# A change to a kernel

A Trainium2 kernel in Tile. Each change is traced through the code before it is run; then its result is given, and at the end why.

## The reference

~~~python
import numpy as np
def setup_inputs():
    return {
        "x": np.random.randn(8192, 8192).astype(np.float32),
    }
def reference(x: np.ndarray) -> np.ndarray:
    return np.var(x, axis=1)
import numpy as _np_drawn
_drawn = setup_inputs
def setup_inputs():
    _np_drawn.random.seed(267945924)
    return _drawn()
~~~

## The kernel

This version passes the check below.

~~~python
from contextlib import ExitStack
import concourse.bass as bass
import concourse.tile as tile
from concourse import bass_utils, mybir
from concourse.masks import make_identity
from concourse._compat import with_exitstack
@with_exitstack
def kernel_body(
    ctx: ExitStack,
    tc: tile.TileContext,
    x: bass.AP,
    out: bass.AP,
):
    nc = tc.nc
    P = 128
    n, m = x.shape
    FMAX = nc.vector.BN_STATS_FMAX
    assert m % FMAX == 0
    nsub = m // FMAX
    assert n % P == 0
    ntiles = n // P
    x_t = x.rearrange("(t p) (s f) -> t p s f", p=P, f=FMAX)
    out_t = out.rearrange("(t p) -> t p", p=P)
    data = ctx.enter_context(tc.tile_pool(name="data", bufs=4))
    stats = ctx.enter_context(tc.tile_pool(name="stats", bufs=8))
    singles = ctx.enter_context(tc.tile_pool(name="singles", bufs=1))
    psum = ctx.enter_context(tc.tile_pool(name="psum", bufs=1, space=bass.MemoryType.PSUM))
    outp = ctx.enter_context(tc.tile_pool(name="outp", bufs=1))
    var_all = singles.tile([P, ntiles], mybir.dt.float32)
    ident = singles.tile([P, P], mybir.dt.float32)
    make_identity(nc, ident)
    dma_eng = [nc.sync, nc.scalar]
    CH = 2
    spc = nsub // CH
    xts = [None] * ntiles
    LOOK = 3
    def issue_dma(t):
        xt = data.tile([P, nsub, FMAX], mybir.dt.float32)
        for c in range(CH):
            lo = c * spc
            hi = lo + spc
            dma_eng[c % 2].dma_start(out=xt[:, lo:hi, :], in_=x_t[t, :, lo:hi, :])
        xts[t] = xt
    def compute(t):
        xt = xts[t]
        st = stats.tile([P, nsub, nc.vector.BN_STATS_DIM], mybir.dt.float32)
        for j in range(nsub):
            nc.vector.bn_stats(out=st[:, j, :], in_=xt[:, j, :])
        mv = stats.tile([P, nc.vector.BN_AGGR_DIM], mybir.dt.float32)
        nc.vector.bn_aggr(out=mv, in_=st)
        nc.gpsimd.tensor_copy(out=var_all[:, t : t + 1], in_=mv[:, 1:2])
    for t in range(ntiles):
        issue_dma(t)
        if t >= LOOK:
            compute(t - LOOK)
    for t in range(ntiles - LOOK, ntiles):
        compute(t)
    vp = psum.tile([ntiles, P], mybir.dt.float32)
    nc.tensor.transpose(vp, var_all, ident)
    vs = outp.tile([ntiles, P], mybir.dt.float32)
    nc.scalar.copy(vs, vp)
    nc.sync.dma_start(out=out_t, in_=vs)
_INS = ['x']
_OUTS = [((8192,), 'float32')]
def kernel(**inputs):
    import numpy as _np
    import concourse.bacc as _bacc
    import concourse.tile as _tile
    from concourse import mybir as _mybir
    from concourse.bass_utils import run_bass_kernel_spmd as _run
    nc = _bacc.Bacc("TRN2", target_bir_lowering=False, num_devices=1)
    arrays, args = {}, []
    for name in _INS:
        a = _np.ascontiguousarray(inputs[name])
        if a.dtype.kind in "iu":
            a = a.astype(_np.int64)
        arrays[f"in_{name}_dram"] = a
        args.append(nc.dram_tensor(f"in_{name}_dram", a.shape, _mybir.dt.from_np(a.dtype), kind="ExternalInput").ap())
    for i, (shape, dtype) in enumerate(_OUTS):
        dt = _mybir.dt.from_np(_np.dtype(dtype))
        args.append(nc.dram_tensor(f"out_{i}_dram", shape, dt, kind="ExternalOutput").ap())
    with _tile.TileContext(nc) as tc:
        kernel_body(tc, *args)
    r = _run(nc, [arrays], core_ids=[0])
    got = tuple(r.results[0][f"out_{i}_dram"] for i in range(len(_OUTS)))
    return got[0]
~~~

## The check

Each version is built for the chip and then run in the instruction-level simulator with its race detector on. The run must end, and the outputs must be finite and agree with the reference within bounds. A version can fail by a data race, a semaphore race, a deadlock, NaN or inf, wrong values, a read of memory that it has not written, or a refusal by the build. The simulator fills memory that was never written with NaN and refuses most reads of bytes that still belong to an earlier tile. Tile gives a tile its slot at its first write; tiles of one tag take their slots in the order in which the code first writes them, while other ready work may be reordered; a deadlock over slots is found when the kernel is built. The race detector takes semaphore waits and drains, with what follows from them, as order. Queue order serves between TensorE's matmuls and transposes, except in the row-tile case below; on another engine it does not order a compute instruction's write after an earlier compute instruction's read, whatever the distance. It also counts as data races, when nothing orders them, two engines on one PSUM bank and 32-partition quadrant, reads included; two matmuls from different row tiles of one tiling mode into one bank and quadrant; and two Pool instructions in which different Q7 cores both read or both write the same 16 partitions, the cores being counted from each operand's start partition. A wait on an engine's compute instruction covers its earlier compute instructions. Most reads of SBUF or PSUM bytes last written under another tensor's name are refused, padding included.

## Change 1, to the kernel above

~~~diff
--- before.py
+++ after.py
@@ -1,9 +1,19 @@
 from contextlib import ExitStack
 import concourse.bass as bass
 import concourse.tile as tile
-from concourse import bass_utils, mybir
+from concourse import mybir
 from concourse.masks import make_identity
 from concourse._compat import with_exitstack
+FP32 = mybir.dt.float32
+ACTF = mybir.ActivationFunctionType
+ALU = mybir.AluOpType
+class Counted:
+    def __init__(self, engine, sem):
+        self.engine, self.sem, self.n = engine, sem, 0
+    def mark(self, ins):
+        ins.then_inc(self.sem, 1)
+        self.n += 1
+        return (self.sem, self.n)
 @with_exitstack
 def kernel_body(
     ctx: ExitStack,
@@ -14,52 +24,172 @@
     nc = tc.nc
     P = 128
     n, m = x.shape
-    FMAX = nc.vector.BN_STATS_FMAX
-    assert m % FMAX == 0
-    nsub = m // FMAX
-    assert n % P == 0
-    ntiles = n // P
-    x_t = x.rearrange("(t p) (s f) -> t p s f", p=P, f=FMAX)
-    out_t = out.rearrange("(t p) -> t p", p=P)
-    data = ctx.enter_context(tc.tile_pool(name="data", bufs=4))
-    stats = ctx.enter_context(tc.tile_pool(name="stats", bufs=8))
-    singles = ctx.enter_context(tc.tile_pool(name="singles", bufs=1))
-    psum = ctx.enter_context(tc.tile_pool(name="psum", bufs=1, space=bass.MemoryType.PSUM))
-    outp = ctx.enter_context(tc.tile_pool(name="outp", bufs=1))
-    var_all = singles.tile([P, ntiles], mybir.dt.float32)
-    ident = singles.tile([P, P], mybir.dt.float32)
-    make_identity(nc, ident)
-    dma_eng = [nc.sync, nc.scalar]
-    CH = 2
-    spc = nsub // CH
-    xts = [None] * ntiles
-    LOOK = 3
-    def issue_dma(t):
-        xt = data.tile([P, nsub, FMAX], mybir.dt.float32)
-        for c in range(CH):
-            lo = c * spc
-            hi = lo + spc
-            dma_eng[c % 2].dma_start(out=xt[:, lo:hi, :], in_=x_t[t, :, lo:hi, :])
-        xts[t] = xt
-    def compute(t):
-        xt = xts[t]
-        st = stats.tile([P, nsub, nc.vector.BN_STATS_DIM], mybir.dt.float32)
-        for j in range(nsub):
-            nc.vector.bn_stats(out=st[:, j, :], in_=xt[:, j, :])
-        mv = stats.tile([P, nc.vector.BN_AGGR_DIM], mybir.dt.float32)
-        nc.vector.bn_aggr(out=mv, in_=st)
-        nc.gpsimd.tensor_copy(out=var_all[:, t : t + 1], in_=mv[:, 1:2])
-    for t in range(ntiles):
-        issue_dma(t)
-        if t >= LOOK:
-            compute(t - LOOK)
-    for t in range(ntiles - LOOK, ntiles):
-        compute(t)
-    vp = psum.tile([ntiles, P], mybir.dt.float32)
-    nc.tensor.transpose(vp, var_all, ident)
-    vs = outp.tile([ntiles, P], mybir.dt.float32)
-    nc.scalar.copy(vs, vp)
-    nc.sync.dma_start(out=out_t, in_=vs)
+    F = nc.vector.BN_STATS_FMAX
+    J = 2
+    NT = n // (P * J)
+    H = m // 2
+    SLOTS = 3
+    NA = 5120
+    x_t = x.rearrange("(t p j) f -> t p (j f)", p=P, j=J)
+    out_tj = out.rearrange("(t q) -> t q", q=P * J)
+    x_r = x.rearrange("(r p) f -> r p f", p=P)
+    out_r = out.rearrange("(r p) -> r p", p=P)
+    def sbuf(name, shape):
+        return nc.alloc_sbuf_tensor(name, shape, FP32).ap()
+    slots = [sbuf(f"slot{i}", [P, J * m]) for i in range(SLOTS)]
+    ssq = sbuf("ssq", [P, J, NT])
+    means = sbuf("means", [P, n // P])
+    mv = [sbuf(f"mv{j}", [P, 32]) for j in range(J)]
+    vl = [sbuf(f"vl{j}", [P, P]) for j in range(J)]
+    parts = sbuf("parts", [P, 2])
+    tmp = sbuf("tmp", [P, 9])
+    ident = sbuf("ident", [P, P])
+    vs = sbuf("vs", [NT - 1, P, J])
+    tail = [2048, 2048, 1024] + [F] * 5 + [F // 2] * 2
+    nb = len(tail) - 3
+    st = [sbuf("st0", [P, m // F * 6]), sbuf("st1", [P, nb * 6 + 3])]
+    pair = nc.alloc_psum_tensor("pair", [P, H], FP32).ap()
+    pairs = [pair, nc.alloc_sbuf_tensor("pair1", [P, H], mybir.dt.bfloat16).ap()]
+    vps = [pair[0 : NT - 1, H - (j + 1) * F : H - (j + 1) * F + P] for j in range(J)]
+    sem = tc.alloc_semaphore
+    V, A, G, T = (Counted(e, sem(f"done_{s}")) for e, s in
+                  ((nc.vector, "v"), (nc.scalar, "a"), (nc.gpsimd, "g"), (nc.tensor, "t")))
+    landed = [sem(f"landed{i}") for i in range(SLOTS)]
+    stored = sem("stored")
+    sp = nc.sync
+    def wait(engine, *marks):
+        for s, v in marks:
+            engine.wait_ge(s, v)
+    def row_sum(acc, src, scale, *marks, odd=0, at=0):
+        wait(nc.vector, *marks)
+        w = src.shape[1]
+        return V.mark(nc.vector.tensor_tensor_reduce(
+            out=pairs[odd][:, at : at + w // 2], in0=src[:, 0 : w // 2], in1=src[:, w // 2 : w],
+            scale=scale, scalar=0.0, op0=ALU.add, op1=ALU.add, accum_out=acc))
+    def row_sq(mean, src, acc, *marks):
+        wait(nc.scalar, *marks)
+        return A.mark(nc.scalar.activation(out=src, in_=src, func=ACTF.Square, bias=mean, scale=-1.0, accum_out=acc))
+    def piece(dst, src, *marks):
+        wait(sp, *marks)
+        s = sem(f"piece{len(pieces)}")
+        sp.dma_start(out=dst, in_=src).then_inc(s, 16)
+        pieces.append((s, 16))
+        return pieces[-1]
+    pieces = []
+    def rows_of(t):
+        return [slots[t % SLOTS][:, j * m : (j + 1) * m] for j in range(J)]
+    with tc.tile_critical(no_gpsimd_drain=True):
+        wait(nc.gpsimd, G.mark(nc.gpsimd.memset(ident, 0.0)))
+        make_identity(nc, ident, nomemset=True)
+        nc.gpsimd.memset(st[1][:, nb * 6 : nb * 6 + 1], float(NA))
+        for j in range(J):
+            nc.gpsimd.memset(mv[j], 0.0)
+        ready = G.mark(nc.gpsimd.memset(tmp, 0.0))
+        free = {}
+        for t in range(NT - 1):
+            last = t == NT - 2
+            rows = rows_of(t)
+            if last:
+                whole = slots[t % SLOTS]
+                got = [piece(whole[:, lo:hi], x_t[t, :, lo:hi], free[t - SLOTS])
+                       for lo, hi in ((0, m), (m, m + H), (m + H, 2 * m))]
+            else:
+                if t >= SLOTS:
+                    wait(sp, free[t - SLOTS])
+                sp.dma_start(out=slots[t % SLOTS], in_=x_t[t]).then_inc(landed[t % SLOTS], 16)
+                got = [(landed[t % SLOTS], 16 * (t // SLOTS + 1))]
+            for j in range(J):
+                c = t * J + j
+                mean = means[:, c : c + 1]
+                if last and j == J - 1:
+                    row_sum(parts[:, 0:1], rows[j][:, 0:H], 1.0 / m, ok, got[1], odd=1)
+                    ok = row_sum(parts[:, 1:2], rows[j][:, H:m], 1.0 / m, got[2])
+                    wait(nc.scalar, ok)
+                    ok = A.mark(nc.scalar.activation(out=mean, in_=parts[:, 0:1], func=ACTF.Identity,
+                                                     bias=parts[:, 1:2]))
+                else:
+                    ok = row_sum(mean, rows[j], 1.0 / m, got[0] if j == 0 else ok, odd=j)
+                free[t] = row_sq(mean, rows[j], ssq[:, j, t : t + 1], ok)
+        all_sq = free[NT - 2]
+        r = J * (NT - 1)
+        rows = rows_of(NT - 1)
+        got = []
+        for j, widths in enumerate(([2048] * 4, tail)):
+            lo = 0
+            for w in widths:
+                got.append(((lo, w), piece(rows[j][:, lo : lo + w], x_r[r + j, :, lo : lo + w],
+                                           *([free[NT - 1 - SLOTS]] if not got else []))))
+                lo += w
+        first, second = got[:4], got[4:]
+        def bn(j, i, lo, w, *marks):
+            wait(nc.vector, *marks)
+            return V.mark(nc.vector.bn_stats(out=st[j][:, i * 6 : i * 6 + 6], in_=rows[j][:, lo : lo + w]))
+        def line(j, ok):
+            wait(nc.vector, ok, ready)
+            ok = V.mark(nc.vector.bn_aggr(out=mv[j][:, 0:2], in_=st[j]))
+            wait(nc.vector, ok)
+            for b in range(0, P, 32):
+                ok = V.mark(nc.vector.transpose(vl[j][0:32, b : b + 32], mv[j][b : b + 32, :]))
+            return ok
+        def store(dst, src, *marks):
+            wait(sp, *marks)
+            sp.dma_start(out=dst, in_=src).then_inc(stored, 16)
+        i = 0
+        for (lo, w), ok in first:
+            for c in range(lo, lo + w, F):
+                ok = bn(0, i, c, F, ok) if c == lo else bn(0, i, c, F)
+                i += 1
+        line0 = line(0, ok)
+        k, s2, s3, m_a, d, e, q1, q2, q3 = [tmp[:, i : i + 1] for i in range(9)]
+        parts1 = [(rows[1][:, lo : lo + w], ok) for (lo, w), ok in second[:3]]
+        ok_k = row_sum(k, parts1[0][0], 1.0 / 2048, parts1[0][1])
+        row_sq(k, parts1[0][0], q1, ok_k)
+        ok2 = row_sum(s2, parts1[1][0], 1.0 / NA, parts1[1][1], at=1024)
+        row_sq(k, parts1[1][0], q2, ok2)
+        for j in range(J):
+            wait(nc.tensor, *([ready, all_sq] if j == 0 else []))
+            t_ok = T.mark(nc.tensor.transpose(vps[j], ssq[:, j, 0 : NT - 1], ident))
+            wait(nc.vector, t_ok)
+            vs_ok = V.mark(nc.vector.tensor_scalar(out=vs[:, :, j], in0=vps[j], scalar1=1.0 / m, scalar2=None,
+                                                   op0=ALU.mult))
+        ok3 = row_sum(s3, parts1[2][0], 1.0 / NA, parts1[2][1], at=2048)
+        sq3 = row_sq(k, parts1[2][0], q3, ok3)
+        g = nc.gpsimd
+        b = nb * 6
+        def small(ins, *marks):
+            return G.mark(ins)
+        wait(g, ok2)
+        ok = small(g.tensor_scalar(out=m_a, in0=k, scalar1=2048.0 / NA, scalar2=0.0, op0=ALU.mult, op1=ALU.add))
+        wait(g, ok)
+        ok = small(g.tensor_tensor(out=m_a, in0=m_a, in1=s2, op=ALU.add))
+        wait(g, ok, ok3)
+        ok = small(g.tensor_tensor(out=st[1][:, b + 1 : b + 2], in0=m_a, in1=s3, op=ALU.add))
+        wait(g, ok)
+        ok = small(g.tensor_tensor(out=d, in0=st[1][:, b + 1 : b + 2], in1=k, op=ALU.subtract))
+        wait(g, ok)
+        ok = small(g.tensor_tensor(out=e, in0=d, in1=d, op=ALU.mult))
+        wait(g, ok)
+        ok = small(g.tensor_scalar(out=e, in0=e, scalar1=float(NA), scalar2=0.0, op0=ALU.mult, op1=ALU.add))
+        wait(g, ok, sq3)
+        ok = small(g.tensor_tensor(out=q1, in0=q1, in1=e, op=ALU.subtract))
+        wait(g, ok)
+        ok = small(g.tensor_tensor(out=q2, in0=q2, in1=q1, op=ALU.add))
+        wait(g, ok)
+        g_ok = small(g.tensor_tensor(out=st[1][:, b + 2 : b + 3], in0=q3, in1=q2, op=ALU.add))
+        for i, ((lo, w), ok) in enumerate(second[3:]):
+            ok = bn(1, i, lo, w, ok)
+        wait(nc.vector, g_ok)
+        line1 = line(1, ok)
+        store(out_r[r : r + 1], vl[0][1:2, :], line0)
+        store(out_tj[0:16], vs[0:16], vs_ok)
+        store(out_tj[16 : NT - 1], vs[16 : NT - 1])
+        store(out_r[r + 1 : r + 2], vl[1][1:2, :], line1)
+    tc.close()
+    tc.compile()
+    end = nc.cur_bb.bb.instructions
+    first = next(i for i, ins in enumerate(end) if ins.engine == nc.gpsimd.engine)
+    nc.gpsimd.wait_ge(stored, 64)
+    end.insert(first, end.pop())
 _INS = ['x']
 _OUTS = [((8192,), 'float32')]
 def kernel(**inputs):
~~~

### Trace

1. The diff, hunk by hunk.
 - Imports and globals: drops `bass_utils`, adds `Counted`, whose `mark` increments a semaphore by 1 and returns the count to wait for.
 - Setup: the pools are replaced by fixed SBUF tensors (three slots, `ssq`, `means`, `mv`, `vl`, `parts`, `tmp`, `ident`, `vs`, `st`, bf16 `pair1`) and a PSUM `pair` over all banks; adds `V/A/G/T`, `landed`, `stored` and the piece semaphores.
 - Main loop: 31 tiles of 256 rows; VectorE sums, ScalarE squares.
 - Tail: 256 rows by `bn_stats`, partly by sums and squares; two transposes; four stores.
 - End: `tc.close()`, `tc.compile()`, and a moved wait on `stored`.

2. Space. NT = 8192/256 = 32, H = 4096. Slots: 3 x 65536 = 196608. `pair1` 8192; `ssq` 256; `means` 256; `mv` 256; `vl` 1024; `parts` 8; `tmp` 36; `ident` 512; `vs` 1024; `st0` 16*6*4 = 384; `st1` (7*6+3)*4 = 180. The total is 208736 bytes. The Trainium skill gives about 208 KiB usable, so about 4,100 bytes remain, and rounding fifteen small tensors does not use that. `pair` is 4096 fp32 = 16 KiB, exactly PSUM's eight banks.

3. Slot reuse. Is a slot overwritten while still being read? Tile 0 is loaded with `landed[0]` at 16; tile 3 waits `free[0]`, the mark of the j=1 square of tile 0. That square waits for its VectorE sum, and a wait covers earlier instructions, so both rows are finished. Tile 15 waits `free[12]` and its consumer waits 16*6 = 96. Tile 30 uses slot 0 and waits `free[27]`; tile 31 uses slot 1 and waits `free[28]`. The next DMA on a `landed` semaphore is issued only after the previous count was consumed, so no two DMAs share one in flight. Each piece has its own semaphore.

4. The throwaway output of `row_sum`. Can two VectorE writes to `pair` be unordered? At (t, j=0) only `got[0]` is waited for. The previous `pair` writer is (t-1, j=0), whose mark VectorE waited for at (t-1, j=1) through `ok`. For `pair1`, (t, 1) waits for the mark of (t, 0), a later count than (t-1, 1). At tile 30, the first half waits `ok` of (30, 0) and writes `pair1`; the second half writes `pair`, whose last writer is that same (30, 0). Closed. Output types: fp32 into PSUM is the 4-byte case, and both inputs are in SBUF at partition 0. The bf16 output goes to SBUF while `accum_out` stays fp32; the printed accumulators are all fp32.

5. ScalarE. `row_sq` overwrites `src` in place, after `wait(nc.scalar, *marks)` on the sum that read it. For the last row, the Identity activation adds the two `parts` after waiting for the second sum, which covers the first; the square then waits for its mark before using `mean` as bias. The result is (mean - x)^2 accumulated into its own `ssq` column.

6. The transposes. TensorE waits `ready` (identity) and `all_sq` (all of `ssq[:, :, 0:31]`). `vps[0]` starts at column 3584, bank 7; `vps[1]` at 3072, bank 6. Could VectorE be writing those banks? Its last full write of `pair` is (30, 0), before `all_sq`. The later sums write columns 0..1023, 1024..2047 and 2048..2559, banks 0 to 4. VectorE's read of bank 7 may overlap the second transpose in bank 6: different banks. Each read waits `t_ok`. Row t of the transpose holds partition p, stored at `vs[t, p, j]`, which matches row t*256 + 2p + j.

7. Tail, first 128 rows. Four pieces of 2048 give 16 chunks, i = 0..15, filling the 96 columns of `st0`. `line` waits for the last `bn_stats` and `ready`, aggregates to `mv[:, 0:2]`, waits again, and transposes four 32x32 blocks; columns 2..31 come from the memset. Row 1 of `vl` is the variance. `x_r[62]` begins at row 7936 = 31*256, matching `out_r[62]`.

8. Tail, second 128 rows. Widths 2048+2048+1024 = 5120 = `NA`; with 5*512 + 2*256 the total is 8192. Does `tmp`'s memset race with the VectorE write of `k`? `line(0, ...)` already put a wait on `ready` in VectorE's queue ahead of it. The ScalarE writes of `q1`..`q3` follow VectorE marks, so they are ordered too. GpSimd's `m_a` write follows `ok2`, hence also the memset.

9. The GpSimd chain. m_a = k*2048/NA + s2, plus s3, is the mean of 5120 elements; d is that mean minus k; q1+q2+q3 - NA*d*d is the sum of squared deviations. Every dependent instruction waits for its predecessor's mark; `ok3` precedes the use of `s3`, and `sq3` covers all three ScalarE accumulators. All operands are in SBUF and begin at partition 0, so each Q7 core stays on its own partitions. The triple (count, mean, M2) lands in columns 42..44; `bn_stats` writes 0..41. That `bn_aggr` takes count-weighted triples and a flat list is not printed; the Trainium skill does not say.

10. Circular waits? VectorE waits for TensorE, which needs the squares of tile 30, which need earlier VectorE sums. VectorE waits `g_ok` only after issuing `ok3`; `sq3` needs `ok3` and no later VectorE work. SP's store waits come after all its loads have been issued. No cycle appears among these.

11. Stores. The `vl` stores wait `line0` and `line1`; the second `vs` store stands behind `vs_ok` on SP. Four increments of 16 give 64, and the only wait on `stored` asks for all of them. Source `vs[0:16]` is [16, 128, 2] against destination [16, 256]: equal counts and order, though whether the builder accepts unequal shapes is not shown.

12. The ending. `end = nc.cur_bb.bb.instructions` is taken after the compile, and the wait is put before its first GpSimd instruction. If that block held the body, GpSimd would wait before the memset of `ident` and the run would deadlock. The printed lines do not show the block, nor how the outer `with` treats a closed context. `no_gpsimd_drain=True` leaves no GpSimd result unconsumed, since VectorE waits `g_ok`.

13. Weighing. No race, bad value or cycle follows from the printed body. The riskiest new access is the reuse of `pair`, across VectorE and then TensorE, closed by `wait(nc.tensor, *([ready, all_sq] if j == 0 else []))` and the alternation with `pair1`. What remains is builder acceptance of the shapes and the hand-edited ending. The forecast is a pass.

Verdict before the run: it passes the check (chance of passing: 75 in 100).

### Result

The version passed the check. It also gave the right result on a Trainium2 chip.

## Why change 1 passed

A near version failed with a data race:

~~~text
RaceCondition: Single-core race (core 0)
READ(ident) without proper synchronization with prior op WRITE(ident) which is Pool instruction #5, but this READ is only synchronized with Pool instructions through #4.
Prior Instruction I-57 :  PL Memset out=[dt.float32@ident_set:[[128, 128], [1, 128]]] mode=Const constant=0 
Current Instruction I-58 :  PL TensorScalarAffineSelect out=[dt.float32@ident_set:[[128, 128], [1, 128]]] in=[R[Pool_val_1065353216_59], dt.float32@ident_set:[[128, 128], [1, 128]]] base=0 pattern=[[-1, 128]] channel_multiplier=1 compare_op=AluOpType.not_equal fill_value=nan 
~~~

From that version to this one (the hunks that bear on the fault; one other is left out):

~~~diff
--- before.py
+++ after.py
@@ -50,4 +50,5 @@
     st = [sbuf("st0", [P, m // F * 6]), sbuf("st1", [P, nb * 6 + 3])]
     pair = nc.alloc_psum_tensor("pair", [P, H], FP32).ap()
+    pairs = [pair, nc.alloc_sbuf_tensor("pair1", [P, H], mybir.dt.bfloat16).ap()]
     vps = [pair[0 : NT - 1, H - (j + 1) * F : H - (j + 1) * F + P] for j in range(J)]
     sem = tc.alloc_semaphore
@@ -60,9 +61,9 @@
         for s, v in marks:
             engine.wait_ge(s, v)
-    def row_sum(acc, src, scale, *marks):
+    def row_sum(acc, src, scale, *marks, odd=0, at=0):
         wait(nc.vector, *marks)
         w = src.shape[1]
         return V.mark(nc.vector.tensor_tensor_reduce(
-            out=pair[:, 0 : w // 2], in0=src[:, 0 : w // 2], in1=src[:, w // 2 : w],
+            out=pairs[odd][:, at : at + w // 2], in0=src[:, 0 : w // 2], in1=src[:, w // 2 : w],
             scale=scale, scalar=0.0, op0=ALU.add, op1=ALU.add, accum_out=acc))
     def row_sq(mean, src, acc, *marks):
@@ -79,5 +80,6 @@
         return [slots[t % SLOTS][:, j * m : (j + 1) * m] for j in range(J)]
     with tc.tile_critical(no_gpsimd_drain=True):
-        make_identity(nc, ident)
+        wait(nc.gpsimd, G.mark(nc.gpsimd.memset(ident, 0.0)))
+        make_identity(nc, ident, nomemset=True)
         nc.gpsimd.memset(st[1][:, nb * 6 : nb * 6 + 1], float(NA))
         for j in range(J):
@@ -101,5 +103,5 @@
                 mean = means[:, c : c + 1]
                 if last and j == J - 1:
-                    row_sum(parts[:, 0:1], rows[j][:, 0:H], 1.0 / m, got[1])
+                    row_sum(parts[:, 0:1], rows[j][:, 0:H], 1.0 / m, ok, got[1], odd=1)
                     ok = row_sum(parts[:, 1:2], rows[j][:, H:m], 1.0 / m, got[2])
                     wait(nc.scalar, ok)
@@ -107,5 +109,5 @@
                                                      bias=parts[:, 1:2]))
                 else:
-                    ok = row_sum(mean, rows[j], 1.0 / m, *([got[0]] if j == 0 else []))
+                    ok = row_sum(mean, rows[j], 1.0 / m, got[0] if j == 0 else ok, odd=j)
                 free[t] = row_sq(mean, rows[j], ssq[:, j, t : t + 1], ok)
         all_sq = free[NT - 2]
@@ -143,5 +145,5 @@
         ok_k = row_sum(k, parts1[0][0], 1.0 / 2048, parts1[0][1])
         row_sq(k, parts1[0][0], q1, ok_k)
-        ok2 = row_sum(s2, parts1[1][0], 1.0 / NA, parts1[1][1])
+        ok2 = row_sum(s2, parts1[1][0], 1.0 / NA, parts1[1][1], at=1024)
         row_sq(k, parts1[1][0], q2, ok2)
         for j in range(J):
@@ -151,5 +153,5 @@
             vs_ok = V.mark(nc.vector.tensor_scalar(out=vs[:, :, j], in0=vps[j], scalar1=1.0 / m, scalar2=None,
                                                    op0=ALU.mult))
-        ok3 = row_sum(s3, parts1[2][0], 1.0 / NA, parts1[2][1])
+        ok3 = row_sum(s3, parts1[2][0], 1.0 / NA, parts1[2][1], at=2048)
         sq3 = row_sq(k, parts1[2][0], q3, ok3)
         g = nc.gpsimd
~~~

The place that broke in the near version is the identity's set-up on the Pool queue. There `make_identity(nc, ident)` issued its own memset and then the affine select with nothing between them. The message names that pair: I-57, the Memset writing `ident` (Pool instruction #5), and I-58, the TensorScalarAffineSelect reading it, synchronized only through #4.

In this version `wait(nc.gpsimd, G.mark(nc.gpsimd.memset(ident, 0.0)))` marks the memset and makes the Pool queue wait for that mark; `make_identity(nc, ident, nomemset=True)` then leaves only the select. The rule comes from the message and the check: inside `tile_critical`, queue order on Pool does not order a read after a write. The Trainium skill says, of different Q7 cores, that consecutive Pool instructions are no barrier between them.

The same diff orders the throwaway sums. Before it, every `row_sum` wrote `pair[:, 0 : w // 2]`, and no sum waited for the mark of an earlier one; j = 1 had no wait at all except in the last tile, where it waited for its piece. Now `got[0] if j == 0 else ok` with `odd=j` puts an awaited mark between two writes of each buffer, and `at=1024` and `at=2048` keep the tail's sums apart. The near run stopped before those lines, so that they would have raced is likely, not run.

The near version's ending is not printed; here `end.insert(first, end.pop())` moves the `stored` wait ahead of the first Pool instruction of that block.

The trace in hindsight. The forecast was right. Step 4 settles the second risk, the sums' outputs, through tile 30. The first risk was missed: no step tests the memset of `ident` against the select that reads it, though step 6 takes the identity as covered by `ready`; that mark orders TensorE after Pool, not Pool's own pair.

Step 9 holds: each later instruction of the chain waits for its predecessor's mark, and the first waits `ok2`, a VectorE mark, having no Pool predecessor but the `tmp` memset, covered through `ready`. Step 2 miscounts when it speaks of fifteen small tensors: besides the slots and `pair1` the code allocates twelve; its byte total is right.

The pass settles the doubts of steps 9, 11 and 12: the flat aggregate, the unequal store shapes and the ending. Those steps rested on lines not printed.

To carry over. When a kernel moves into a critical section with hand-made semaphores, check each helper that issues several Pool instructions on one buffer, such as `make_identity`, for a wait between its write and its read, and check scratch outputs written repeatedly by one engine.
